# A change to a kernel

A Trainium2 kernel in raw Bass for eight cores. Each change is traced through the code before it is run; then its result is given, and at the end why.

## The inputs

From the reference program:

~~~python
D_MODEL = 1024
BATCH = 4
SEQ = 8192
DEPTH = 1
N_META = 16
ATT_HEAD_DIM = 128
ATT_HEADS = D_MODEL // ATT_HEAD_DIM
ATT_WIDTH = ATT_HEADS * ATT_HEAD_DIM
LRU_WIDTH = D_MODEL
LRU_BLOCK_DIM = 64
LRU_BLOCKS = LRU_WIDTH // LRU_BLOCK_DIM
MIX_WIDTH = ATT_WIDTH + LRU_WIDTH
IN_WIDTH = 4 * ATT_WIDTH + 2 * LRU_WIDTH
CONV_WIDTH = 4
LRU_C = 8.0
Q_BLOCK = 128
RMS_EPS = 1e-6
def setup_inputs(seed: int = 0) -> dict:
    key = jax.random.key(seed)
    ks = jax.random.split(key, 16)
    f32 = jnp.float32
    x = jax.random.normal(ks[0], (BATCH, SEQ, D_MODEL), f32)
    meta_tokens = jax.random.normal(ks[1], (N_META, D_MODEL), f32)
    pre_g = 1.0 + 0.02 * jax.random.normal(ks[2], (DEPTH, D_MODEL), f32)
    post_g = 1.0 + 0.02 * jax.random.normal(ks[3], (DEPTH, D_MODEL), f32)
    w_in = jax.random.normal(ks[4], (DEPTH, D_MODEL, IN_WIDTH), f32) * D_MODEL ** -0.5
    w_out = jax.random.normal(ks[5], (DEPTH, MIX_WIDTH, D_MODEL), f32) * MIX_WIDTH ** -0.5
    att_out_g = 1.0 + 0.02 * jax.random.normal(ks[6], (DEPTH, ATT_WIDTH), f32)
    lru_out_g = 1.0 + 0.02 * jax.random.normal(ks[7], (DEPTH, LRU_WIDTH), f32)
    conv_w = jax.random.normal(ks[8], (DEPTH, CONV_WIDTH, LRU_WIDTH), f32) * CONV_WIDTH ** -0.5
    conv_b = 0.1 * jax.random.normal(ks[9], (DEPTH, LRU_WIDTH), f32)
    gate_a_w = jax.random.normal(ks[10], (DEPTH, LRU_BLOCKS, LRU_BLOCK_DIM, LRU_BLOCK_DIM), f32) * LRU_BLOCK_DIM ** -0.5
    gate_a_b = 0.1 * jax.random.normal(ks[11], (DEPTH, LRU_WIDTH), f32)
    gate_x_w = jax.random.normal(ks[12], (DEPTH, LRU_BLOCKS, LRU_BLOCK_DIM, LRU_BLOCK_DIM), f32) * LRU_BLOCK_DIM ** -0.5
    gate_x_b = 0.1 * jax.random.normal(ks[13], (DEPTH, LRU_WIDTH), f32)
    a_c = jax.random.uniform(ks[14], (DEPTH, LRU_WIDTH), f32, 0.9, 0.999)
    a0 = a_c ** (1.0 / LRU_C)
    lru_lambda = jnp.log(a0) - jnp.log1p(-a0)
    return {"x": x, "meta_tokens": meta_tokens, "pre_g": pre_g, "post_g": post_g,
            "w_in": w_in, "w_out": w_out, "att_out_g": att_out_g, "lru_out_g": lru_out_g,
            "conv_w": conv_w, "conv_b": conv_b, "gate_a_w": gate_a_w, "gate_a_b": gate_a_b,
            "gate_x_w": gate_x_w, "gate_x_b": gate_x_b, "lru_lambda": lru_lambda}
~~~

## The kernel

This version passes the check below. Parts that the changes do not touch are left out, as marked.

~~~python
import numpy as np
import ml_dtypes
from contextlib import ExitStack
import concourse.bass as bass
import concourse.mybir as mybir
from concourse.bass_utils import run_bass_kernel_spmd
F32 = mybir.dt.float32
BF16 = mybir.dt.bfloat16
AF = mybir.ActivationFunctionType
ALU = mybir.AluOpType
D = 1024
NCH = 8
H = 8
N_META = 16
EPS = 1e-6
NV = 88
QSCALE = float(1.0 / np.sqrt(128.0))
def build(SEQ):
    NQ = SEQ // 256
    assert NQ % 8 == 0
    NG = NQ // 4
    NBK = 2 * NQ + 1
    TOK = NBK * 128
    MYT = NQ * 128
    tiles = [(b0, min(4, NBK - b0)) for b0 in range(0, NBK, 4)]
    NT = len(tiles)
    nc = bass.Bass("TRN2", target_bir_lowering=False)
    pe, act, dve, pool, sp = nc.tensor, nc.scalar, nc.vector, nc.gpsimd, nc.sync
    def sem(name):
        return nc.alloc_semaphore(name=name)
    xs_d = nc.dram_tensor("xs", [TOK, D], F32, kind="ExternalInput").ap()
    win_d = nc.dram_tensor("w_in", [D, 6 * D], F32, kind="ExternalInput").ap()
    wout_d = nc.dram_tensor("w_out", [2 * D, D], F32, kind="ExternalInput").ap()
    vecs_d = nc.dram_tensor("vecs", [128, NV], F32, kind="ExternalInput").ap()
    pg_d = nc.dram_tensor("pg_bc", [128, D], F32, kind="ExternalInput").ap()
    gw_d = nc.dram_tensor("gatew", [128, 2, NCH, 128], F32, kind="ExternalInput").ap()
    cbf_d = nc.dram_tensor("cbf", [128, 3, 128], BF16, kind="ExternalInput").ap()
    cf_d = nc.dram_tensor("cf32", [128, 2, 128], F32, kind="ExternalInput").ap()
    km_d = nc.dram_tensor("kmask", [128, 3], F32, kind="ExternalInput").ap()
    tm_d = nc.dram_tensor("tmask", [128, 256], F32, kind="ExternalInput").ap()
    y_d = nc.dram_tensor("y", [MYT, D], F32, kind="ExternalOutput").ap()
    KTs = nc.dram_tensor("KTs", [H, 128, TOK], BF16).ap()
    Vs = nc.dram_tensor("Vs", [H, TOK, 128], BF16).ap()
    As = nc.dram_tensor("As", [H, 128, MYT], BF16).ap()
    Qs = nc.dram_tensor("Qs", [H, 128, MYT], BF16).ap()
    Gs = nc.dram_tensor("Gs", [H, 128, MYT], BF16).ap()
    Ls = nc.dram_tensor("Ls", [NCH, 128, MYT], BF16).ap()
    win_v = win_d.rearrange("(c p) n -> p c n", p=128)
    wout_v = wout_d.rearrange("(c p) n -> p c n", p=128)
    Hq = nc.dram_tensor("Hq", [128, MYT], BF16).ap()
    prg_d = nc.dram_tensor("prg_bc", [128, D], F32, kind="ExternalInput").ap()
    vecs = nc.alloc_sbuf_tensor("vecs_s", [128, NV], F32)
    der = nc.alloc_sbuf_tensor("der_s", [128, 48], F32)
    cbf = nc.alloc_sbuf_tensor("cbf_s", [128, 3, 128], BF16)
    km = nc.alloc_sbuf_tensor("km_s", [128, 3], F32)
    tm = nc.alloc_sbuf_tensor("tm_s", [128, 256], F32)
    cst = nc.alloc_sbuf_tensor("cst_s", [128, 8], F32)
    onesb = nc.alloc_sbuf_tensor("onesb_s", [128, 2], BF16)
    rl = nc.alloc_sbuf_tensor("rl_s", [128, NQ], F32)
    ra = nc.alloc_sbuf_tensor("ra_s", [128, NQ], F32)
    tmp8 = nc.alloc_sbuf_tensor("tmp8_s", [128, 64], F32)
# ... lines 62 to 65 left out
    def agh(h):
        return der[:, 40 + h:41 + h]
    def conv_b(c):
        return vecs[:, 24 + c:25 + c]
    def conv_w(c, j):
        return vecs[:, 56 + c * 4 + j:57 + c * 4 + j]
    def s1(c):
        return der[:, c:c + 1]
    def s2(c):
        return der[:, 8 + c:9 + c]
    def hba(c):
        return der[:, 16 + c:17 + c]
    def hbx(c):
        return der[:, 24 + c:25 + c]
    def lgh(c):
        return der[:, 32 + c:33 + c]
    def my_blocks(b0, nb):
        return [bi for bi in range(nb) if (b0 + bi) % 2 == 0 and (b0 + bi) >= 2]
# ... lines 84 to 87 left out
    def const_sp():
        sp.dma_start(out=vecs[:], in_=vecs_d[:, :]).then_inc(s_ld0, 16)
        sp.dma_start(out=cbf[:], in_=cbf_d[:, :, :]).then_inc(s_ld0, 16)
        sp.dma_start(out=km[:], in_=km_d[:, :]).then_inc(s_ld0, 16)
        sp.dma_start(out=tm[:], in_=tm_d[:, :]).then_inc(s_ld0, 16)
    def const_pool():
        pool.memset(cst[:, 0:1], 1.0).then_inc(s_cst, 1)
        pool.memset(cst[:, 1:2], -0.5).then_inc(s_cst, 1)
        pool.memset(onesb[:], 1.0).then_inc(s_cst, 1)
        pool.wait_ge(s_cst, 3)
    def const_act():
        act.wait_ge(s_ld0, 64)
        act.activation(out=tmp8[:, 0:8], in_=vecs[:, 48:56], func=AF.Exp, scale=-1.0).then_inc(s_tmp8, 1)
        act.wait_ge(s_tmp8, 1)
        act.activation(out=tmp8[:, 8:16], in_=tmp8[:, 0:8], func=AF.Ln, bias=1.0).then_inc(s_tmp8, 1)
    def const_dve():
        dve.wait_ge(s_ld0, 64)
        dve.wait_ge(s_tmp8, 2)
        dve.tensor_scalar(out=der[:, 0:8], in0=tmp8[:, 8:16], scalar1=-4.0, scalar2=None, op0=ALU.mult).then_inc(s_der, 1)
        dve.tensor_scalar(out=der[:, 8:16], in0=tmp8[:, 8:16], scalar1=4.0, scalar2=None, op0=ALU.mult).then_inc(s_der, 1)
        dve.tensor_scalar(out=der[:, 16:32], in0=vecs[:, 32:48], scalar1=0.5, scalar2=None, op0=ALU.mult).then_inc(s_der, 1)
        dve.tensor_scalar(out=der[:, 32:40], in0=vecs[:, 16:24], scalar1=0.5, scalar2=None, op0=ALU.mult).then_inc(s_der, 1)
        dve.tensor_scalar(out=der[:, 40:48], in0=vecs[:, 8:16], scalar1=0.5, scalar2=None, op0=ALU.mult).then_inc(s_der, 1)
    const_sp()
    const_pool()
    const_act()
    const_dve()
    with ExitStack() as es:
        Wb = es.enter_context(nc.sbuf_tensor("Wb", [128, NCH, 6 * D], BF16))
        prg = es.enter_context(nc.sbuf_tensor("prg", [128, D], F32))
        GW = es.enter_context(nc.sbuf_tensor("GW", [128, 2, NCH, 128], BF16))
        Dg = es.enter_context(nc.sbuf_tensor("Dg", [128, NCH, 4, 128], BF16))
        xt = [es.enter_context(nc.sbuf_tensor(f"xt{i}", [128, D], F32)) for i in range(2)]
        ss = es.enter_context(nc.sbuf_tensor("ss", [128, 2, 3], F32))
        ub = [es.enter_context(nc.sbuf_tensor(f"ub{i}", [128, D], BF16)) for i in range(2)]
        uTs = [es.enter_context(nc.sbuf_tensor(f"uT{i}", [128, NCH, 4, 128], BF16)) for i in range(2)]
        kst = [es.enter_context(nc.sbuf_tensor(f"kst{i}", [128, 512], BF16)) for i in range(2)]
        vst = [es.enter_context(nc.sbuf_tensor(f"vst{i}", [128, 4, 128], BF16)) for i in range(2)]
        qst = [es.enter_context(nc.sbuf_tensor(f"qst{i}", [128, 256], BF16)) for i in range(2)]
        gst = [es.enter_context(nc.sbuf_tensor(f"gst{i}", [128, 256], BF16)) for i in range(2)]
        lst = [es.enter_context(nc.sbuf_tensor(f"lst{i}", [128, 256], BF16)) for i in range(2)]
        gt = es.enter_context(nc.sbuf_tensor("gt", [128, 256], F32))
        tgt = es.enter_context(nc.sbuf_tensor("tgt", [128, 256], F32))
        Gsg = es.enter_context(nc.sbuf_tensor("Gsg", [128, 4, 256], F32))
        xlb = es.enter_context(nc.sbuf_tensor("xlb", [128, NCH, 4 + 512], BF16))
        xc = es.enter_context(nc.sbuf_tensor("xc", [128, 512], F32))
        xcb = es.enter_context(nc.sbuf_tensor("xcb", [128, 512], BF16))
        trt = es.enter_context(nc.sbuf_tensor("trt", [128, 512], F32))
        tit = es.enter_context(nc.sbuf_tensor("tit", [128, 512], F32))
        tht = es.enter_context(nc.sbuf_tensor("tht", [128, 512], F32))
        At = es.enter_context(nc.sbuf_tensor("At", [128, 4, 512], F32))
        Vt = es.enter_context(nc.sbuf_tensor("Vt", [128, 4, 512], F32))
        T1 = es.enter_context(nc.sbuf_tensor("T1", [128, 4, 512], F32))
        Hc = [es.enter_context(nc.sbuf_tensor(f"Hc{i}", [128, 512], F32)) for i in range(2)]
        carry = es.enter_context(nc.sbuf_tensor("carry", [128, NCH], F32))
        hs2 = es.enter_context(nc.sbuf_tensor("hs2", [128, 256], F32))
        sqa = [es.enter_context(nc.sbuf_tensor(f"sqa{i}", [128, 256], F32)) for i in range(2)]
        sqs = es.enter_context(nc.sbuf_tensor("sqs", [128, 256], BF16))
        TP = es.enter_context(nc.psum_tensor("TP", [128, NCH, 128], BF16))
        PX = es.enter_context(nc.psum_tensor("PX", [128, 512], F32))
        PK = es.enter_context(nc.psum_tensor("PK", [128, 512], F32))
        PV = es.enter_context(nc.psum_tensor("PV", [128, 512], F32))
        PQ = es.enter_context(nc.psum_tensor("PQ", [128, 512], F32))
        PC = es.enter_context(nc.psum_tensor("PC", [128, 512], F32))
        PR = es.enter_context(nc.psum_tensor("PR", [128, 512], F32))
        PI = es.enter_context(nc.psum_tensor("PI", [128, 512], F32))
# ... lines 154 to 162 left out
        s_ub = sem("ub")
        s_tr = sem("tr")
        s_uT = sem("uT")
        s_px = sem("px")
        s_pq = sem("pq")
        s_pk = sem("pk")
        s_pga = sem("pga")
        s_pc = sem("pc")
        s_pv = sem("pvf")
        s_pgl = sem("pgl")
        s_pr = sem("pr")
        s_pi = sem("pi")
        s_xlb = sem("xlb")
        s_qev = sem("qev")
        s_kev = sem("kev")
        s_vev = sem("vev")
        s_ga = sem("ga")
        s_gmul = sem("gmul")
        s_tail = sem("tail")
        s_xc = sem("xc")
        s_xcb = sem("xcb")
        s_tgl = sem("tgl")
        s_gsg = sem("gsg")
        s_tr2 = sem("tanh_r")
        s_ti2 = sem("tanh_i")
        s_a = sem("a")
        s_th = sem("th")
        s_t1 = sem("t1")
        s_tm = sem("tmask")
        s_v2 = sem("v2")
        s_v3 = sem("v3")
        s_rt = sem("root")
        s_vb = sem("vb")
        s_scan = sem("scan")
        s_carry = sem("carry")
        s_h2 = sem("h2")
        s_hacc = sem("hacc")
        s_sqs = sem("sqs")
        s_lst = sem("lst")
        s_kst = [sem(f"kst{i}") for i in range(2)]
        s_vst = [sem(f"vst{i}") for i in range(2)]
        s_qst = [sem(f"qst{i}") for i in range(2)]
        s_gst = [sem(f"gst{i}") for i in range(2)]
        s_lout = [sem(f"lout{i}") for i in range(2)]
        s_sqo = sem("sqo")
        NS = NT * NCH
        QC, KC, VC, AC, XC, GC = (i * D for i in range(6))
        WORD = [(m, half) for half in range(2) for m in (XC, QC, KC, AC, VC, GC)]
        def weight_group(m, cc):
            return s_wg[WORD.index((m, cc // 4))]
        def tile_of(s):
            ti, cc = divmod(s, NCH)
            b0, nb = tiles[ti]
            mb = my_blocks(b0, nb)
            return ti, cc, b0, nb, mb, len(mb) * 128, (b0 + mb[0] - 2) // 2 * 128
        def v_unit(s):
            ti, cc, b0, nb, mb, QW, q0 = tile_of(s)
            bi, half = cc % 4, cc // 4
            if bi >= nb:
                return None
            return bi, half, 2 * b0 + half * nb + bi
        def next_blocks(s, at):
            ti, cc = divmod(s, NCH)
            if ti + 1 >= NT:
                return []
            return [4 * (ti + 1) + bi for bi in range(tiles[ti + 1][1]) if at[bi] == cc]
        SQ_AT, TR_AT = (0, 1, 3, 5), (1, 2, 4, 6)
        def mine(t, mb, nb):
            if len(mb) == 2:
                return t.rearrange("p (b t) -> p b t", b=4)[:, mb[0]:mb[0] + 3:2, :]
            return t[:, mb[0] * 128:(mb[0] + 1) * 128]
        def packed(t, mb):
            return t.rearrange("p (b t) -> p b t", b=2) if len(mb) == 2 else t
        def front_sp():
            def x_load(n):
                if n >= 2:
                    sp.wait_ge(s_ub, n - 1)
                sp.dma_start(out=xt[n % 2][:], in_=xs_d[n * 128:(n + 1) * 128, :]).then_inc(s_x[n % 2], 16)
            sp.dma_start(out=prg[:], in_=prg_d[:, :]).then_inc(s_prg, 16)
            for n in range(tiles[0][1] + 2):
                x_load(n)
            loaded = tiles[0][1] + 2
            for s in range(NS + 4):
                if s < NS:
                    ti, cc, b0, nb, mb, QW, q0 = tile_of(s)
                    for n in next_blocks(s, SQ_AT):
                        if n + 2 < NBK and n + 2 >= loaded:
                            x_load(n + 2)
                    sp.wait_ge(s_qev, s + 1)
                    sp.dma_start(out=Qs[cc, :, q0:q0 + QW], in_=qst[s % 2][:, :QW]).then_inc(s_qst[s % 2], 16)
                    sp.wait_ge(s_kev, s + 1)
                    sp.dma_start(out=KTs[cc, :, b0 * 128:b0 * 128 + nb * 128],
                                 in_=kst[s % 2][:, :nb * 128]).then_inc(s_kst[s % 2], 16)
                    sp.wait_ge(s_gmul, s + 1)
                    sp.dma_start(out=Gs[cc, :, q0:q0 + QW], in_=gst[s % 2][:, :QW]).then_inc(s_gst[s % 2], 16)
                    unit = v_unit(s)
                    if unit:
                        bi, half, v = unit
                        sp.wait_ge(s_vev, v + 1)
                        sp.dma_start(out=Vs.rearrange("h t d -> t h d")[(b0 + bi) * 128:(b0 + bi + 1) * 128,
                                                                        half * 4:(half + 1) * 4, :],
                                     in_=vst[v % 2][:, :, :]).then_inc(s_vst[v % 2], 16)
                p = s - 4
                if p >= 0:
                    ti, cc, b0, nb, mb, QW, q0 = tile_of(p)
                    sp.wait_ge(s_lst, p + 1)
                    sp.dma_start(out=Ls[cc, :, q0:q0 + QW], in_=lst[p % 2][:, :QW]).then_inc(s_lout[p % 2], 16)
                    if cc == NCH - 1:
                        sp.wait_ge(s_sqs, ti + 1)
                        sp.dma_start(out=Hq[:, q0:q0 + QW], in_=sqs[:, :QW]).then_inc(s_sqo, 16)
        def front_pool():
            for i, (m, half) in enumerate(WORD):
                pool.dma_start(out=Wb[:, :, m + half * 512:m + (half + 1) * 512],
                               in_=win_v[:, :, m + half * 512:m + (half + 1) * 512]).then_inc(s_wg[i], 16)
                if i == 0:
                    pool.dma_start(out=GW[:, :, :, :], in_=gw_d[:, :, :, :]).then_inc(s_gw, 16)
            def norm(n):
                t = ss[:, n % 2, :]
                pool.wait_ge(s_sq, n + 1)
                pool.tensor_scalar(out=t[:, 1:2], in0=t[:, 0:1], scalar1=1.0 / D, scalar2=EPS, op0=ALU.mult,
                                   op1=ALU.add).then_inc(s_ms, 1)
                pool.wait_ge(s_ms, n + 1)
                if n >= 2:
                    pool.wait_ge(s_ub, n - 1)
                pool.tensor_tensor(out=t[:, 2:3], in0=t[:, 1:2], in1=nhalf, op=ALU.pow).then_inc(s_rs, 1)
            for c in range(NCH):
                pool.memset(xlb[:, c, 0:4], 0.0).then_inc(s_zero, 1)
            pool.memset(carry[:, :], 0.0).then_inc(s_zero, 1)
            for n in range(tiles[0][1]):
                norm(n)
            for s in range(NS + 4):
                if s < NS:
                    ti, cc, b0, nb, mb, QW, q0 = tile_of(s)
                    TW = nb * 128
                    for n in next_blocks(s, SQ_AT):
                        norm(n)
                    pool.wait_ge(s_pc, s + 1)
                    pool.tensor_copy(out=xlb[:, cc, 1:4], in_=xlb[:, cc, TW + 1:TW + 4]).then_inc(s_tail, 1)
                p = s - 4
                if p >= 0:
                    ti, cc, b0, nb, mb, QW, q0 = tile_of(p)
                    TW = nb * 128
                    pool.wait_ge(s_scan, p + 1)
                    pool.tensor_copy(out=carry[:, cc:cc + 1], in_=Hc[p % 2][:, TW - 1:TW]).then_inc(s_carry, 1)
                    h = mine(Hc[p % 2][:, :], mb, nb)
                    if cc == 0:
                        if ti >= 2:
                            pool.wait_ge(s_sqs, ti - 1)
                        pool.tensor_tensor(out=packed(sqa[ti % 2][:, :QW], mb), in0=h, in1=h,
                                           op=ALU.mult).then_inc(s_h2, 1)
                    else:
                        pool.wait_ge(s_hacc, (NCH - 1) * ti + cc - 1)
                        pool.tensor_tensor(out=packed(hs2[:, :QW], mb), in0=h, in1=h, op=ALU.mult).then_inc(s_h2, 1)
                        pool.wait_ge(s_h2, p + 1)
                        pool.tensor_tensor(out=sqa[ti % 2][:, :QW], in0=sqa[ti % 2][:, :QW], in1=hs2[:, :QW],
                                           op=ALU.add).then_inc(s_hacc, 1)
                    if cc == NCH - 1:
                        pool.wait_ge(s_hacc, (NCH - 1) * (ti + 1))
                        if ti >= 1:
                            pool.wait_ge(s_sqo, 16 * ti)
                        pool.tensor_copy(out=sqs[:, :QW], in_=sqa[ti % 2][:, :QW]).then_inc(s_sqs, 1)
        def front_pe():
            pe.wait_ge(s_ld0, 64)
            def transposes(n):
                pe.wait_ge(s_ub, n + 1)
                if n >= 1:
                    pe.wait_ge(s_uT, n)
                for c in range(NCH):
                    m = pe.transpose(out=TP[:, c, :], in_=ub[n % 2][:, c * 128:(c + 1) * 128], identity=identb)
                m.then_inc(s_tr, 1)
            for n in range(tiles[0][1]):
                transposes(n)
            for s in range(NS):
                ti, cc, b0, nb, mb, QW, q0 = tile_of(s)
                TW = nb * 128
                uT = uTs[ti % 2]
                def wide(m, out):
                    if ti == 0 and cc % 4 == 0:
                        pe.wait_ge(weight_group(m, cc), 16)
                    for c in range(NCH):
                        rhs = uT[:, c, :nb, :].rearrange("p b t -> p (b t)") if nb == 4 else uT[:, c, 0, :]
                        i = pe.matmul(out[:, :TW], lhsT=Wb[:, c, m + cc * 128:m + (cc + 1) * 128], rhs=rhs,
                                      start=c == 0, stop=c == NCH - 1, skip_group_check=True)
                    return i
                def own(m):
                    if ti == 0 and cc % 4 == 0:
                        pe.wait_ge(weight_group(m, cc), 16)
                    for c in range(NCH):
                        rhs = uT[:, c, mb[0]:mb[0] + 3:2, :] if len(mb) == 2 else uT[:, c, mb[0], :]
                        i = pe.matmul(packed(PQ[:, :QW], mb), lhsT=Wb[:, c, m + cc * 128:m + (cc + 1) * 128], rhs=rhs,
                                      start=c == 0, stop=c == NCH - 1, skip_group_check=True)
                    return i
                if cc == 0:
                    pe.wait_ge(s_uT, b0 + nb)
                if s >= 1:
                    pe.wait_ge(s_xlb, s)
                wide(XC, PX).then_inc(s_px, 1)
                if s >= 1:
                    pe.wait_ge(s_gsg, s)
                own(QC).then_inc(s_pq, 1)
                if s >= 1:
                    pe.wait_ge(s_kev, s)
                wide(KC, PK).then_inc(s_pk, 1)
                pe.wait_ge(s_qev, s + 1)
                own(AC).then_inc(s_pga, 1)
                pe.wait_ge(s_xlb, s + 1)
                if s == 0:
                    pe.wait_ge(s_zero, 9)
                    pe.wait_ge(s_dg, 32)
                    pe.wait_ge(s_gw, 16)
                if s >= 1:
                    pe.wait_ge(s_xcb, s)
                if ti >= 1:
                    pe.wait_ge(s_tail, s - NCH + 1)
                for j in range(4):
                    i = pe.matmul(PC[:, :TW], lhsT=Dg[:, cc, j, :], rhs=xlb[:, cc, 1 + j:1 + j + TW], start=j == 0,
                                  stop=j == 3, skip_group_check=True)
                i.then_inc(s_pc, 1)
                unit = v_unit(s)
                if unit:
                    bi, half, v = unit
                    if ti == 0 and bi == 0:
                        pe.wait_ge(weight_group(VC, cc), 16)
                    if v >= 1:
                        pe.wait_ge(s_vev, v)
                    for c in range(NCH):
                        i = pe.matmul(PV[:, :], lhsT=uT[:, c, bi, :], rhs=Wb[:, c, VC + half * 512:VC + (half + 1) * 512],
                                      start=c == 0, stop=c == NCH - 1, skip_group_check=True)
                    i.then_inc(s_pv, 1)
                pe.wait_ge(s_gmul, s + 1)
                own(GC).then_inc(s_pgl, 1)
                for n in next_blocks(s, TR_AT):
                    transposes(n)
                pe.wait_ge(s_xcb, s + 1)
                if s >= 1:
                    pe.wait_ge(s_tr2, s)
                    pe.wait_ge(s_ti2, s)
                pe.matmul(PR[:, :TW], lhsT=GW[:, 0, cc, :], rhs=xcb[:, :TW], start=True, stop=True,
                          skip_group_check=True).then_inc(s_pr, 1)
                pe.matmul(PI[:, :TW], lhsT=GW[:, 1, cc, :], rhs=xcb[:, :TW], start=True, stop=True,
                          skip_group_check=True).then_inc(s_pi, 1)
        def front_act():
            def squares(n):
                act.wait_ge(s_x[n % 2], 16 * (n // 2 + 1))
                if n >= 2:
                    act.wait_ge(s_tr, n - 1)
                    act.wait_ge(s_rs, n - 1)
                act.activation(out=ub[n % 2][:], in_=xt[n % 2][:], func=AF.Square,
                               accum_out=ss[:, n % 2, 0:1]).then_inc(s_sq, 1)
            def evict(n):
                ti, bi = n // 4, n % 4
                act.wait_ge(s_tr, n + 1)
                if ti >= 2 and bi == 0:
                    act.wait_ge(s_pgl, NCH * (ti - 1))
                act.activation(out=uTs[ti % 2][:, :, bi, :], in_=TP[:, :, :], func=AF.Identity).then_inc(s_uT, 1)
            def roots(b):
                TW = tile_of(4 * b)[3] * 128
                act.wait_ge(s_v3, 4 * (b + 1))
                act.activation(out=Vt[:, :, :TW], in_=Vt[:, :, :TW], func=AF.Sqrt, scale=0.25).then_inc(s_rt, 1)
            for n in range(tiles[0][1]):
                squares(n)
# ... lines 424 to 426 left out
            for s in range(NS + 1):
                if s == NS:
                    roots(NS // 4 - 1)
                    break
                ti, cc, b0, nb, mb, QW, q0 = tile_of(s)
                TW = nb * 128
                act.wait_ge(s_px, s + 1)
                if ti >= 1:
                    act.wait_ge(s_tail, s - NCH + 1)
                act.activation(out=xlb[:, cc, 4:4 + TW], in_=PX[:, :TW], func=AF.Identity).then_inc(s_xlb, 1)
                act.wait_ge(s_pq, s + 1)
                if s >= 2:
                    act.wait_ge(s_qst[s % 2], 16 * (s // 2))
                act.activation(out=qst[s % 2][:, :QW], in_=PQ[:, :QW], func=AF.Identity, scale=QSCALE).then_inc(s_qev, 1)
                act.wait_ge(s_pk, s + 1)
                if s >= 2:
                    act.wait_ge(s_kst[s % 2], 16 * (s // 2))
                act.activation(out=kst[s % 2][:, :TW], in_=PK[:, :TW], func=AF.Identity).then_inc(s_kev, 1)
                if s % 4 == 0 and s >= 4:
                    roots(s // 4 - 1)
                act.wait_ge(s_pga, s + 1)
                if s >= 1:
                    act.wait_ge(s_gmul, s)
                act.activation(out=gt[:, :QW], in_=PQ[:, :QW], func=AF.Tanh, scale=0.5).then_inc(s_ga, 1)
                for n in next_blocks(s, SQ_AT):
                    squares(n)
                act.wait_ge(s_pgl, s + 1)
                if s >= 1:
                    act.wait_ge(s_gsg, s)
                act.activation(out=tgt[:, :QW], in_=PQ[:, :QW], func=AF.Tanh, scale=0.5).then_inc(s_tgl, 1)
                for n in next_blocks(s, TR_AT):
                    evict(n)
                act.wait_ge(s_pr, s + 1)
                if s >= 1:
                    act.wait_ge(s_th, s)
                act.activation(out=trt[:, :TW], in_=PR[:, :TW], func=AF.Tanh, scale=0.5, bias=hba(cc)).then_inc(s_tr2, 1)
                act.wait_ge(s_pi, s + 1)
                if s >= 1:
                    act.wait_ge(s_t1, s)
                act.activation(out=tit[:, :TW], in_=PI[:, :TW], func=AF.Tanh, scale=0.5, bias=hbx(cc)).then_inc(s_ti2, 1)
                act.wait_ge(s_tr2, s + 1)
                if s >= 4:
                    act.wait_ge(s_scan, s - 3)
                act.activation(out=At[:, s % 4, :TW], in_=trt[:, :TW], func=AF.Exp, scale=s1(cc),
                               bias=s1(cc)).then_inc(s_a, 1)
                if s >= 1:
                    act.wait_ge(s_v3, s)
                act.activation(out=tht[:, :TW], in_=trt[:, :TW], func=AF.Tanh, scale=s2(cc), bias=s2(cc)).then_inc(s_th, 1)
        def front_dve():
            def scaled(n):
                dve.wait_ge(s_rs, n + 1)
                dve.scalar_tensor_tensor(out=ub[n % 2][:], in0=xt[n % 2][:], scalar=ss[:, n % 2, 2:3], in1=prg[:, :],
                                         op0=ALU.mult, op1=ALU.mult).then_inc(s_ub, 1)
# ... lines 480 to 487 left out
            for s in range(NS + 4):
                r = s - 1
                if 0 <= r < NS:
                    ti, cc, b0, nb, mb, QW, q0 = tile_of(r)
                    TW = nb * 128
                    dve.wait_ge(s_ti2, r + 1)
                    dve.wait_ge(s_xc, r + 1)
                    if r >= 4:
                        dve.wait_ge(s_vb, r - 3)
                    dve.scalar_tensor_tensor(out=T1[:, r % 4, :TW], in0=tit[:, :TW], scalar=1.0, in1=xc[:, :TW],
                                             op0=ALU.add, op1=ALU.mult).then_inc(s_t1, 1)
                    dve.wait_ge(s_a, r + 1)
                    if r >= 4:
                        dve.wait_ge(s_scan, r - 3)
                    dve.tensor_tensor(out=Vt[:, r % 4, :TW], in0=At[:, r % 4, :TW], in1=At[:, r % 4, :TW],
                                      op=ALU.mult).then_inc(s_v2, 1)
                    if ti == 0:
                        dve.wait_ge(s_t1, r + 1)
                        dve.tensor_tensor(out=T1[:, r % 4, 0:256], in0=T1[:, r % 4, 0:256], in1=tm[:, :],
                                          op=ALU.mult).then_inc(s_tm, 1)
                    dve.wait_ge(s_v2, r + 1)
                    dve.wait_ge(s_th, r + 1)
                    dve.scalar_tensor_tensor(out=Vt[:, r % 4, :TW], in0=Vt[:, r % 4, :TW], scalar=1.0, in1=tht[:, :TW],
                                             op0=ALU.add, op1=ALU.mult).then_inc(s_v3, 1)
                if s < NS:
                    ti, cc, b0, nb, mb, QW, q0 = tile_of(s)
                    TW = nb * 128
                    dve.wait_ge(s_ga, s + 1)
                    if s >= 2:
                        dve.wait_ge(s_gst[s % 2], 16 * (s // 2))
                    dve.scalar_tensor_tensor(out=gst[s % 2][:, :QW], in0=gt[:, :QW], scalar=1.0, in1=PQ[:, :QW],
                                             op0=ALU.add, op1=ALU.mult).then_inc(s_gmul, 1)
                    dve.wait_ge(s_pc, s + 1)
                    if s >= 1:
                        dve.wait_ge(s_pi, s)
                    dve.tensor_scalar(out=xcb[:, :TW], in0=PC[:, :TW], scalar1=conv_b(cc), scalar2=None,
                                      op0=ALU.add).then_inc(s_xcb, 1)
                    if s >= 1:
                        dve.wait_ge(s_t1, s)
                    dve.tensor_scalar(out=xc[:, :TW], in0=PC[:, :TW], scalar1=conv_b(cc), scalar2=None,
                                      op0=ALU.add).then_inc(s_xc, 1)
                p = s - 4
                if p >= 0:
                    tip, cp, b0p, nbp, mbp, QWp, q0p = tile_of(p)
                    TWp = nbp * 128
                    dve.wait_ge(s_rt, p // 4 + 1)
                    dve.wait_ge(s_t1, p + 1)
                    if tip == 0:
                        dve.wait_ge(s_tm, p + 1)
                    dve.tensor_tensor(out=Vt[:, p % 4, :TWp], in0=T1[:, p % 4, :TWp], in1=Vt[:, p % 4, :TWp],
                                      op=ALU.mult).then_inc(s_vb, 1)
                if s < NS:
                    unit = v_unit(s)
# ... lines 541 to 545 left out
                        dve.tensor_copy(out=vst[v % 2][:, :, :],
                                        in_=PV[:, :].rearrange("p (h d) -> p h d", h=4)).then_inc(s_vev, 1)
                if p >= 0:
                    dve.wait_ge(s_vb, p + 1)
                    if tip >= 1:
                        dve.wait_ge(s_carry, p - NCH + 1)
                    else:
                        dve.wait_ge(s_zero, 9)
                    if p >= 2:
                        dve.wait_ge(s_h2, p - 1)
                        dve.wait_ge(s_lst, p - 1)
                    dve.tensor_tensor_scan(out=Hc[p % 2][:, :TWp], data0=At[:, p % 4, :TWp], data1=Vt[:, p % 4, :TWp],
                                           initial=carry[:, cp:cp + 1], op0=ALU.mult, op1=ALU.add).then_inc(s_scan, 1)
                if s < NS:
                    for n in next_blocks(s, SQ_AT):
                        scaled(n)
                if p >= 0:
                    dve.wait_ge(s_scan, p + 1)
                    dve.wait_ge(s_gsg, p + 1)
                    if p >= 2:
                        dve.wait_ge(s_lout[p % 2], 16 * (p // 2))
                    dve.scalar_tensor_tensor(out=packed(lst[p % 2][:, :QWp], mbp), in0=mine(Hc[p % 2][:, :], mbp, nbp),
                                             scalar=lgh(cp), in1=packed(Gsg[:, p % 4, :QWp], mbp), op0=ALU.mult,
                                             op1=ALU.mult).then_inc(s_lst, 1)
                if s < NS:
                    dve.wait_ge(s_tgl, s + 1)
                    if s >= 4:
                        dve.wait_ge(s_lst, s - 3)
                    dve.scalar_tensor_tensor(out=Gsg[:, s % 4, :QW], in0=tgt[:, :QW], scalar=1.0, in1=PQ[:, :QW],
                                             op0=ALU.add, op1=ALU.mult).then_inc(s_gsg, 1)
        front_sp()
        front_pool()
        front_pe()
        front_act()
        front_dve()
        NV2 = 2 * NBK
        for eng in (sp, pe, act, dve, pool):
            for i in range(2):
                eng.wait_ge(s_kst[i], 16 * (NS // 2))
                eng.wait_ge(s_qst[i], 16 * (NS // 2))
                eng.wait_ge(s_gst[i], 16 * (NS // 2))
                eng.wait_ge(s_lout[i], 16 * (NS // 2))
                eng.wait_ge(s_vst[i], 16 * (NV2 // 2))
            eng.wait_ge(s_sqo, 16 * NT)
            eng.wait_ge(s_pi, NS)
            eng.wait_ge(s_th, NS)
    with ExitStack() as es_outer:
        acc = es_outer.enter_context(nc.sbuf_tensor("acc", [128, MYT], F32))
        s_attg = sem("attg")
        s_acc = sem("acc")
        s_as = [[sem(f"as{a}{b}") for b in range(2)] for a in range(2)]
        with ExitStack() as es:
            KT = [es.enter_context(nc.sbuf_tensor(f"KT{i}", [128, TOK], BF16)) for i in range(2)]
            Vh = [es.enter_context(nc.sbuf_tensor(f"Vh{i}", [128, NBK, 128], BF16)) for i in range(2)]
            Qg = [[es.enter_context(nc.sbuf_tensor(f"Qg{a}{b}", [128, 512], BF16)) for b in range(2)] for a in range(2)]
            Gg = [[es.enter_context(nc.sbuf_tensor(f"Gg{a}{b}", [128, 512], BF16)) for b in range(2)] for a in range(2)]
            ast = [[es.enter_context(nc.sbuf_tensor(f"ast{a}{b}", [128, 512], BF16)) for b in range(2)] for a in range(2)]
            NE, NGB, NL, NR, NW = 6, 5, 3, 3, 3
            E = [es.enter_context(nc.sbuf_tensor(f"E{i}", [128, 2, 512], F32)) for i in range(NE)]
            Gb = [es.enter_context(nc.sbuf_tensor(f"Gb{i}", [128, 512], F32)) for i in range(NGB)]
            Lb = [es.enter_context(nc.sbuf_tensor(f"Lb{i}", [128, 2, 512], BF16)) for i in range(NL)]
            R = [es.enter_context(nc.sbuf_tensor(f"R{i}", [128, 512], F32)) for i in range(NR)]
            Wt = [es.enter_context(nc.sbuf_tensor(f"Wt{i}", [128, 2, 512], BF16)) for i in range(NW)]
            sqf = [es.enter_context(nc.sbuf_tensor(f"sqf{i}", [128, 512], F32)) for i in range(2)]
            Z = [es.enter_context(nc.psum_tensor(f"Z{i}", [128, 2, 512], F32)) for i in range(2)]
            C = [es.enter_context(nc.psum_tensor(f"C{i}", [128, 512], F32)) for i in range(2)]
            O = [es.enter_context(nc.psum_tensor(f"O{i}", [128, 512], F32)) for i in range(2)]
            cf = es.enter_context(nc.sbuf_tensor("cf_s", [128, 2, 128], F32))
# ... lines 614 to 657 left out
                def heads(h):
                    s = h % 2
                    sp.dma_start(out=KT[s][:], in_=KTs[h, :, :]).then_inc(s_kT[s], 16)
                    sp.dma_start(out=Vh[s][:, 0, :], in_=Vs[h, 0:128, :]).then_inc(s_vh[s], 16)
                    sp.dma_start(out=Vh[s][:, 1:, :].rearrange("p (s two) d -> p s (two d)", two=2),
                                 in_=Vs[h, 128:, :].rearrange("(s i two) d -> i s (two d)", i=128,
                                                              two=2)).then_inc(s_vh[s], 16)
                def queries(st, gn):
                    it = start_of[(st, gn)]
                    q0 = it["j0"] * 128
                    sp.dma_start(out=Qg[st][gn % 2][:], in_=Qs[it["h"], :, q0:q0 + 512]).then_inc(s_qg[st][gn % 2], 16)
                    sp.dma_start(out=Gg[st][gn % 2][:], in_=Gs[it["h"], :, q0:q0 + 512]).then_inc(s_gg[st][gn % 2], 16)
# ... lines 670 to 685 left out
            def att_pool():
                def square_sum(i):
                    it = its[i]
                    e, q0 = nend[i], it["j0"] * 128
                    pool.wait_ge(s_sq, e + 1)
                    if it["h"] == 0:
                        pool.tensor_copy(out=acc[:, q0:q0 + 512], in_=sqf[e % 2][:, :]).then_inc(s_acc, 1)
                    else:
                        pool.wait_ge(s_acc, e)
                        pool.tensor_tensor(out=acc[:, q0:q0 + 512], in0=acc[:, q0:q0 + 512], in1=sqf[e % 2][:, :],
                                           op=ALU.add).then_inc(s_acc, 1)
                for i in ends:
                    square_sum(i)
# ... lines 699 to 718 left out
                def suffix(i):
                    it = its[i]
                    c0, st = it["col0"], it["st"]
                    pe.wait_ge(s_l, i + 1)
                    if i >= 2:
                        pe.wait_ge(s_r, i - 1)
                    m = pe.matmul(C[st][:, c0:512], lhsT=trineg, rhs=Lb[i % NL][:, 0, c0:512], start=it["first"],
                                  stop=it["last"], skip_group_check=True)
                    if not it["last"]:
                        m = pe.matmul(C[st][:, c0:512], lhsT=trineg, rhs=Lb[i % NL][:, 1, c0:512], start=False, stop=False,
                                      skip_group_check=True)
                    m.then_inc(s_tri, 1)
                def rest(i):
                    it = its[i]
                    c0, st = it["col0"], it["st"]
                    if it["last"]:
                        return
                    pe.wait_ge(s_r, i + 1)
                    for par in range(2):
                        m = pe.matmul(C[st][:, c0:512], lhsT=restneg, rhs=Lb[i % NL][:, par, c0:512], start=False, stop=False,
                                      skip_group_check=True)
                    m.then_inc(s_rest, 1)
# ... lines 741 to 767 left out
            def att_act():
                def expz(i):
                    it = its[i]
                    c0 = it["col0"]
                    act.wait_ge(s_z, i + 1)
                    if i >= NE:
                        act.wait_ge(s_w, i - NE + 1)
                    if it["last"]:
                        act.activation(out=E[i % NE][:, 0, :], in_=Z[i % 2][:, 0, :], func=AF.Exp).then_inc(s_e, 1)
                    else:
                        act.activation(out=E[i % NE][:, :, c0:512], in_=Z[i % 2][:, :, c0:512],
                                       func=AF.Exp).then_inc(s_e, 1)
                def logs(i):
                    it = its[i]
# ... lines 782 to 788 left out
                    if it["last"]:
                        act.activation(out=Lb[i % NL][:, 0, :], in_=E[i % NE][:, 0, :], func=AF.Ln, bias=1.0,
                                       scale=km[:, 0:1]).then_inc(s_l, 1)
                    elif it["sb"] == 0:
                        act.activation(out=Lb[i % NL][:, :, c0:512], in_=E[i % NE][:, :, c0:512], func=AF.Ln, bias=1.0,
                                       scale=km[:, 1:2]).then_inc(s_l, 1)
                    else:
                        act.activation(out=Lb[i % NL][:, :, c0:512], in_=E[i % NE][:, :, c0:512], func=AF.Ln,
                                       bias=1.0).then_inc(s_l, 1)
                def decay(i):
                    it = its[i]
                    c0 = it["col0"]
                    act.wait_ge(s_tri, i + 1)
                    if i >= NR:
                        act.wait_ge(s_w, i - NR + 1)
                    act.activation(out=R[i % NR][:, c0:512], in_=C[it["st"]][:, c0:512], func=AF.Exp).then_inc(s_r, 1)
                def square(i):
                    it = its[i]
                    if not it["last"]:
                        return
                    e = nend[i]
                    act.wait_ge(s_pv, i + 1)
                    if e >= 2:
                        act.wait_ge(s_acc, e - 1)
                    act.activation(out=sqf[e % 2][:, :], in_=O[it["st"]][:, :], func=AF.Square).then_inc(s_sq, 1)
                for k in range(-4, n + 3):
                    if 0 <= k + 4 < n:
# ... lines 816 to 822 left out
            def att_dve():
                def mask(i):
                    it = its[i]
                    c0 = it["col0"]
                    if it["diag"]:
                        dve.wait_ge(s_e, i + 1)
                        dve.tensor_tensor(out=E[i % NE][:, :, c0:c0 + 128], in0=E[i % NE][:, :, c0:c0 + 128],
                                          in1=cf[:, :, :], op=ALU.mult).then_inc(s_em, 1)
                def second(i):
# ... lines 832 to 841 left out
                    dve.scalar_tensor_tensor(out=Gb[pi % NGB][:, c0:512], in0=E[i % NE][:, 0, c0:512], scalar=1.0,
                                             in1=E[i % NE][:, 1, c0:512], op0=ALU.add, op1=ALU.mult).then_inc(s_g, 1)
                def weight0(i):
                    it = its[i]
                    c0 = it["col0"]
                    dve.wait_ge(s_r, i + 1)
                    if i >= NW:
                        dve.wait_ge(s_pv, i - NW + 1)
                    if it["last"]:
                        dve.tensor_tensor(out=Wt[i % NW][:, 0, :], in0=E[i % NE][:, 0, :], in1=R[i % NR][:, :],
                                          op=ALU.mult).then_inc(s_w, 1)
                    else:
                        dve.tensor_tensor(out=Wt[i % NW][:, 0, c0:512], in0=E[i % NE][:, 0, c0:512],
                                          in1=R[i % NR][:, c0:512], op=ALU.mult)
                def weight1(i):
                    it = its[i]
                    if it["last"]:
                        return
                    c0, pi = it["col0"], npair[i]
                    dve.wait_ge(s_g, pi + 1)
                    dve.tensor_tensor(out=Wt[i % NW][:, 1, c0:512], in0=Gb[pi % NGB][:, c0:512], in1=R[i % NR][:, c0:512],
                                      op=ALU.mult).then_inc(s_w, 1)
                def group_end(i):
                    it = its[i]
                    if not it["last"]:
                        return
                    e, st, gn = nend[i], it["st"], it["gn"]
                    dve.wait_ge(s_sq, e + 1)
                    dve.wait_ge(s_gg[st][gn % 2], 16 * (gn // 2 + 1))
                    if gn >= 2:
                        dve.wait_ge(s_as[st][gn % 2], 16 * (gn // 2))
                    dve.scalar_tensor_tensor(out=ast[st][gn % 2][:, :], in0=O[st][:, :], scalar=agh(it["h"]),
                                             in1=Gg[st][gn % 2][:, :], op0=ALU.mult, op1=ALU.mult).then_inc(s_attg, 1)
# ... lines 875 to 897 left out
        with ExitStack() as es:
            Wo = es.enter_context(nc.sbuf_tensor("Wo", [128, 16, D], BF16))
            stage = [es.enter_context(nc.sbuf_tensor(f"stgO{i}", [128, 16, 512], F32)) for i in range(2)]
            la = [es.enter_context(nc.sbuf_tensor(f"la{i}", [128, H, 128], BF16)) for i in range(2)]
            lb = [es.enter_context(nc.sbuf_tensor(f"lb{i}", [128, NCH, 128], BF16)) for i in range(2)]
            accb = es.enter_context(nc.sbuf_tensor("accb", [128, MYT], BF16))
            hqb = es.enter_context(nc.sbuf_tensor("hqb", [128, MYT], BF16))
            pg = es.enter_context(nc.sbuf_tensor("pg_s", [128, D], F32))
# ... lines 906 to 909 left out
            xr = [es.enter_context(nc.sbuf_tensor(f"xr{i}", [128, D], F32)) for i in range(2)]
            yt = [es.enter_context(nc.sbuf_tensor(f"yt{i}", [128, D], F32)) for i in range(2)]
            ot = [es.enter_context(nc.sbuf_tensor(f"ot{i}", [128, D], F32)) for i in range(2)]
            junk = [es.enter_context(nc.sbuf_tensor(f"junkO{i}", [128, D], BF16)) for i in range(2)]
            ssy = es.enter_context(nc.sbuf_tensor("ssy", [128, 8], F32))
            YA = [[es.enter_context(nc.psum_tensor(f"YA{i}{hh}", [128, 512], F32)) for hh in range(2)] for i in range(2)]
            YL = [[es.enter_context(nc.psum_tensor(f"YL{i}{hh}", [128, 512], F32)) for hh in range(2)] for i in range(2)]
# ... lines 917 to 941 left out
                def load(j):
                    s = j % 2
                    if j >= 2:
                        sp.wait_ge(s_yl, 2 * (j - 1))
                        sp.wait_ge(s_ot, j - 1)
                    sp.dma_start(out=la[s][:, :, :],
                                 in_=As.rearrange("c p t -> p c t")[:, :, j * 128:(j + 1) * 128]).then_inc(s_la[s], 16)
                    sp.dma_start(out=lb[s][:, :, :],
                                 in_=Ls.rearrange("c p t -> p c t")[:, :, j * 128:(j + 1) * 128]).then_inc(s_lb[s], 16)
                    sp.dma_start(out=xr[s][:], in_=xs_d[(2 * j + 2) * 128:(2 * j + 3) * 128, :]).then_inc(s_xr[s], 16)
# ... lines 952 to 994 left out
            def out_act():
                act.wait_ge(s_stgO[1], 16)
                for c in range(16):
                    act.activation(out=Wo[:, c, 512:1024], in_=stage[1][:, c, :], func=AF.Identity).then_inc(s_coA, 1)
                for j in range(NQ):
                    s = j % 2
                    act.wait_ge(s_y2, 2 * (j + 1))
                    if j >= 2:
                        act.wait_ge(s_ry, j - 1)
                        act.wait_ge(s_sy, j - 1)
                    act.activation(out=junk[s][:], in_=yt[s][:], func=AF.Square,
                                   accum_out=ssy[:, s * 4:s * 4 + 1]).then_inc(s_sy, 1)
            def out_pool():
# ... lines 1008 to 1011 left out
                for j in range(NQ):
# ... lines 1013 to 1016 left out
                    pool.tensor_scalar(out=ssy[:, s * 4 + 1:s * 4 + 2], in0=ssy[:, s * 4:s * 4 + 1], scalar1=1.0 / D,
                                       scalar2=EPS, op0=ALU.mult, op1=ALU.add).then_inc(s_my, 1)
                    pool.wait_ge(s_my, j + 1)
                    pool.tensor_tensor(out=ssy[:, s * 4 + 2:s * 4 + 3], in0=ssy[:, s * 4 + 1:s * 4 + 2], in1=nhalf,
                                       op=ALU.pow).then_inc(s_ry, 1)
                    pool.wait_ge(s_on, j + 1)
                    pool.wait_ge(s_xr[s], 16 * (j // 2 + 1))
                    pool.tensor_tensor(out=ot[s][:], in0=ot[s][:], in1=xr[s][:], op=ALU.add).then_inc(s_ot, 1)
            def out_dve():
                dve.tensor_copy(out=accb[:, :], in_=acc[:, :]).then_inc(s_accb, 1)
                dve.wait_ge(s_ssa, 1)
                dve.tensor_scalar(out=ra[:, :], in0=YL[1][1][:, 0:NQ], scalar1=1.0 / D, scalar2=EPS, op0=ALU.mult,
                                  op1=ALU.add).then_inc(s_msa, 1)
                dve.wait_ge(s_ssl, 1)
                dve.tensor_scalar(out=rl[:, :], in0=YL[1][0][:, 0:NQ], scalar1=1.0 / D, scalar2=EPS, op0=ALU.mult,
                                  op1=ALU.add).then_inc(s_msa, 1)
                dve.wait_ge(s_stgO[0], 16)
                for c in range(16):
                    dve.tensor_copy(out=Wo[:, c, 0:512], in_=stage[0][:, c, :]).then_inc(s_coD, 1)
                for j in range(NQ):
# ... lines 1037 to 1043 left out
                    for hh in range(2):
# ... lines 1045 to 1050 left out
                        dve.scalar_tensor_tensor(out=yt[s][:, hh * 512:(hh + 1) * 512], in0=YL[s][hh][:, :],
                                                 scalar=rl[:, j:j + 1], in1=yt[s][:, hh * 512:(hh + 1) * 512],
                                                 op0=ALU.mult, op1=ALU.add).then_inc(s_y2, 1)
                    dve.wait_ge(s_ry, j + 1)
                    if j >= 2:
# ... lines 1056 to 1064 left out
def host_inputs(x, meta_tokens, pre_g, post_g, w_in, w_out, att_out_g, lru_out_g, conv_w, conv_b,
                gate_a_w, gate_a_b, gate_x_w, gate_x_b, lru_lambda):
    B, SEQ, _ = x.shape
    NQ = SEQ // 256
    NBK = 2 * NQ + 1
    TOK = NBK * 128
    f32 = np.float32
    bf = ml_dtypes.bfloat16
    def pc(v):
        return np.ascontiguousarray(np.asarray(v, f32).reshape(8, 128).T)
# ... lines 1075 to 1102 left out
    for core in range(2 * B):
# ... lines 1104 to 1119 left out
_CACHE = {}
def kernel(**inputs):
    x = np.asarray(inputs["x"])
    B, SEQ, _ = x.shape
    NQ = SEQ // 256
# ... lines 1125 to 1130 left out
    for core in range(2 * B):
# ... lines 1132 to 1137 left out
~~~

## The check

Each version is built for the chip and then run in the instruction-level simulator with its race detector on. The run must end, and the outputs must be finite and agree with the reference within bounds. A version can fail by a data race, a semaphore race, a deadlock, NaN or inf, wrong values, a read of memory that it has not written, or a refusal by the build. The simulator fills memory that was never written with NaN and refuses most reads of bytes that still belong to an earlier tile.

## Change 1, to the kernel above

~~~diff
--- before.py
+++ after.py
@@ -126,9 +126,10 @@
         qst = [es.enter_context(nc.sbuf_tensor(f"qst{i}", [128, 256], BF16)) for i in range(2)]
         gst = [es.enter_context(nc.sbuf_tensor(f"gst{i}", [128, 256], BF16)) for i in range(2)]
         lst = [es.enter_context(nc.sbuf_tensor(f"lst{i}", [128, 256], BF16)) for i in range(2)]
+        gar = es.enter_context(nc.sbuf_tensor("gar", [128, 256], F32))
         gt = es.enter_context(nc.sbuf_tensor("gt", [128, 256], F32))
         tgt = es.enter_context(nc.sbuf_tensor("tgt", [128, 256], F32))
-        Gsg = es.enter_context(nc.sbuf_tensor("Gsg", [128, 4, 256], F32))
+        Gsg = es.enter_context(nc.sbuf_tensor("Gsg", [128, 5, 256], F32))
         xlb = es.enter_context(nc.sbuf_tensor("xlb", [128, NCH, 4 + 512], BF16))
         xc = es.enter_context(nc.sbuf_tensor("xc", [128, 512], F32))
         xcb = es.enter_context(nc.sbuf_tensor("xcb", [128, 512], BF16))
@@ -182,6 +183,8 @@
         s_xc = sem("xc")
         s_xcb = sem("xcb")
         s_tgl = sem("tgl")
+        s_gar = sem("gar")
+        s_glr = sem("glr")
         s_gsg = sem("gsg")
         s_tr2 = sem("tanh_r")
         s_ti2 = sem("tanh_i")
@@ -358,7 +361,8 @@
                     pe.wait_ge(s_xlb, s)
                 wide(XC, PX).then_inc(s_px, 1)
                 if s >= 1:
-                    pe.wait_ge(s_gsg, s)
+                    pe.wait_ge(s_tgl, s)
+                    pe.wait_ge(s_glr, s)
                 own(QC).then_inc(s_pq, 1)
                 if s >= 1:
                     pe.wait_ge(s_kev, s)
@@ -389,7 +393,8 @@
                         i = pe.matmul(PV[:, :], lhsT=uT[:, c, bi, :], rhs=Wb[:, c, VC + half * 512:VC + (half + 1) * 512],
                                       start=c == 0, stop=c == NCH - 1, skip_group_check=True)
                     i.then_inc(s_pv, 1)
-                pe.wait_ge(s_gmul, s + 1)
+                pe.wait_ge(s_ga, s + 1)
+                pe.wait_ge(s_gar, s + 1)
                 own(GC).then_inc(s_pgl, 1)
                 for n in next_blocks(s, TR_AT):
                     transposes(n)
@@ -448,12 +453,16 @@
                 if s >= 1:
                     act.wait_ge(s_gmul, s)
                 act.activation(out=gt[:, :QW], in_=PQ[:, :QW], func=AF.Tanh, scale=0.5).then_inc(s_ga, 1)
+                act.activation(out=gar[:, :QW], in_=PQ[:, :QW], func=AF.Identity).then_inc(s_gar, 1)
                 for n in next_blocks(s, SQ_AT):
                     squares(n)
                 act.wait_ge(s_pgl, s + 1)
                 if s >= 1:
                     act.wait_ge(s_gsg, s)
                 act.activation(out=tgt[:, :QW], in_=PQ[:, :QW], func=AF.Tanh, scale=0.5).then_inc(s_tgl, 1)
+                if s >= 5:
+                    act.wait_ge(s_lst, s - 4)
+                act.activation(out=Gsg[:, s % 5, :QW], in_=PQ[:, :QW], func=AF.Identity).then_inc(s_glr, 1)
                 for n in next_blocks(s, TR_AT):
                     evict(n)
                 act.wait_ge(s_pr, s + 1)
@@ -512,10 +521,10 @@
                 if s < NS:
                     ti, cc, b0, nb, mb, QW, q0 = tile_of(s)
                     TW = nb * 128
-                    dve.wait_ge(s_ga, s + 1)
+                    dve.wait_ge(s_gar, s + 1)
                     if s >= 2:
                         dve.wait_ge(s_gst[s % 2], 16 * (s // 2))
-                    dve.scalar_tensor_tensor(out=gst[s % 2][:, :QW], in0=gt[:, :QW], scalar=1.0, in1=PQ[:, :QW],
+                    dve.scalar_tensor_tensor(out=gst[s % 2][:, :QW], in0=gt[:, :QW], scalar=1.0, in1=gar[:, :QW],
                                              op0=ALU.add, op1=ALU.mult).then_inc(s_gmul, 1)
                     dve.wait_ge(s_pc, s + 1)
                     if s >= 1:
@@ -565,14 +574,12 @@
                     if p >= 2:
                         dve.wait_ge(s_lout[p % 2], 16 * (p // 2))
                     dve.scalar_tensor_tensor(out=packed(lst[p % 2][:, :QWp], mbp), in0=mine(Hc[p % 2][:, :], mbp, nbp),
-                                             scalar=lgh(cp), in1=packed(Gsg[:, p % 4, :QWp], mbp), op0=ALU.mult,
+                                             scalar=lgh(cp), in1=packed(Gsg[:, p % 5, :QWp], mbp), op0=ALU.mult,
                                              op1=ALU.mult).then_inc(s_lst, 1)
                 if s < NS:
-                    dve.wait_ge(s_tgl, s + 1)
-                    if s >= 4:
-                        dve.wait_ge(s_lst, s - 3)
-                    dve.scalar_tensor_tensor(out=Gsg[:, s % 4, :QW], in0=tgt[:, :QW], scalar=1.0, in1=PQ[:, :QW],
-                                             op0=ALU.add, op1=ALU.mult).then_inc(s_gsg, 1)
+                    dve.wait_ge(s_glr, s + 1)
+                    dve.scalar_tensor_tensor(out=Gsg[:, s % 5, :QW], in0=tgt[:, :QW], scalar=1.0,
+                                             in1=Gsg[:, s % 5, :QW], op0=ALU.add, op1=ALU.mult).then_inc(s_gsg, 1)
         front_sp()
         front_pool()
         front_pe()
~~~

### Trace

1. The hunks in order:
 - Phase one gains `gar` [128,256] F32, and `Gsg` goes from 4 to 5 slots.
 - Semaphores `s_gar` and `s_glr` are new.
 - PE before `own(QC)`: `s_gsg >= s` becomes `s_tgl >= s` and `s_glr >= s`.
 - PE before `own(GC)`: `s_gmul >= s+1` becomes `s_ga` and `s_gar >= s+1`.
 - ACT copies PQ to `gar` after the AC tanh, and PQ to `Gsg[:, s % 5]` after the GC tanh, with `s_lst >= s-4` from s=5.
 - DVE's `gst` product reads `gar` instead of PQ and waits on `s_gar`.
 - DVE's `lst` indexes `p % 5`. The gate product works in place on `Gsg[:, s % 5]` and waits on `s_glr`; its `s_tgl` and `s_lst` waits go.

2. Space. Bytes per partition in phase one before the change: Wb 98304, prg 4096, GW 4096, Dg 8192, xt 8192, ss 24, ub 4096, uT 16384, kst and vst 4096, qst, gst and lst 3072, gt and tgt 2048, Gsg 4096, xlb 8256, xc and xcb 3072, trt, tit and tht 6144, At, Vt and T1 24576, Hc 4096, carry 32, hs2, sqa and sqs 3584. The sum is 206456. The printed globals with NQ=32 are 352+192+768+12+1024+32+4+128+128+256 = 2896, giving 209352. The change adds 1024+1024, giving 211400. The Trainium skill puts usable SBUF at about 208 KiB, which is 212992. About 1592 bytes remain; lines 62 to 65 and 154 to 162 are left out, so the total is not fully formed. Nothing printed exceeds the limit.

3. Legality. Both new instructions are `act.activation` with Identity, from PSUM F32 into SBUF F32. ScalarE may read PSUM and write SBUF. The DVE products now take all operands from SBUF at partition 0. These are legal.

4. PQ itself. At step s the writers are QC, AC and GC. QC(s) waits for `s_tgl` and `s_glr >= s`, so both GC readers of s-1 are done. AC waits `s_qev >= s+1`, the only QC reader. GC waits `s_ga` and `s_gar >= s+1`, the only AC readers. DVE no longer touches PQ. At s=0 QC has no predecessor. PQ closes.

5. `gar` and `gt`. ACT rewrites both at s after `s_gmul >= s`, which means the DVE product of s-1 has read them. DVE waits `s_gar >= s+1`; `gt` was written just before on ACT's strict FIFO, with `gar` completing behind it. Each is written before its first read. Closed.

6. `Gsg`. At s=5 ACT writes slot 0 after `s_lst >= 1`, so lst(0) has read it. At s=9 it writes slot 4 after `s_lst >= 5`, so lst(4) is done. DVE's gsg(s) follows `s_glr >= s+1`, and `tgt` precedes that on ACT. `tgt` is rewritten only after `s_gsg >= s`. Could this wait hang? ACT at s needs lst(s-5), which DVE issues in trip s-1, before gsg(s-1). That trip needs nothing from ACT's copy at s. No cycle here.

7. What else did the removed PE waits carry? On DVE, gsg(s-1) is last in trip s-1, so the old `s_gsg >= s` also told PE that every earlier DVE instruction of that trip had finished. The bank PC has two DVE readers per step:
 `dve.tensor_scalar(out=xcb[:, :TW], in0=PC[:, :TW], ...).then_inc(s_xcb, 1)`
 then `dve.tensor_scalar(out=xc[:, :TW], in0=PC[:, :TW], ...).then_inc(s_xc, 1)`.
 Before the next PC matmuls PE waits `s_xcb >= s`, which covers only the first. No printed PE line waits on `s_xc`. Does another chain order xc(s-1) before PC(s)?

8. Middle trip, s=9. ACT at step 8 waits `s_scan >= 5` before Exp. Scan(4) is issued by DVE in trip 8, behind xc(8). ACT's later `s_xlb` increment for step 9 follows that Exp, and PE waits `s_xlb >= 10` before PC(9). So xc(8) is ordered. The same chain holds for every s from 5 on, since the Exp wait exists at ACT steps s-1 >= 4. The last trips close as well.

9. First trips, s=1. PE's waits before PC(1) are `s_xlb >= 1`, `s_tgl >= 1`, `s_glr >= 1`, `s_kev >= 1`, `s_qev >= 2`, `s_xlb >= 2` and `s_xcb >= 1`.
 - ACT at step 0 waits on px, pq, pk, pga, pgl, pr, pi and its own tr2. Its `s_gmul`, `s_gsg`, `s_th`, `s_t1`, `s_scan` and `s_v3` waits are all guarded off at s=0.
 - `squares(4)` at step 0 needs `s_tr >= 3` and `s_rs >= 3`, from the prologue.
 - The PE work at step 0 needs only `s_xcb >= 1` from this DVE trip.
 - `s_ub` for block 4, which DVE raises after xc(0), is awaited by `transposes(4)` at step 1, after PC(1).
 - The `s_tail` wait starts at ti=1.
 None of these follows xc(0).

10. s=2 to 4. At ACT step 1, `s_gsg >= 1` covers xc(0) only. `s_t1 >= 1` and `s_v3 >= 1` come from the r=0 block, which DVE issues before xc(1). PE's `s_vev` wait at step 1 covers the V unit of trip 0. So xc(1) against PC(2) is open, and likewise xc(2) against PC(3) and xc(3) against PC(4); the scan wait first appears at ACT step 4. The old `s_gsg >= s` closed all four.

11. Could xcb's increment stand for xc? No: xc is a later instruction and still has to read PC when `s_xcb` rises. In time the gap is long, since PE runs PX, Q, K and AC in between, so values would probably be right. But no semaphore orders the PE write against the DVE read. The Trainium skill says a TensorE write and a VectorE read on one bank and quadrant must be guarded by semaphores.

12. Other things carried by the old waits. PR and PI wait on `s_tr2` and `s_ti2`; xcb is guarded by `s_pi`; PV is guarded by `s_vev`; TP by `s_uT`; uT by `s_pgl`. They do not lean on `s_gsg`. Lines 541 to 545 are left out but are DVE lines, and could not make PE wait.

13. The forecast: PQ, `gar` and the five slots hold, but the second reader of PC loses its order in steps 1 to 4. A detector that works on order reports PE's PC write at s=1 against DVE's `xc` read of s=0, on any schedule. One that needs overlap in time might stay silent, and the tight space is a lesser doubt. A data race is expected.

Verdict before the run: it fails with a data race (chance of passing: 17 in 100).

### Result

The version failed with a data race.

~~~text
PsumBankConflict: PSUM bank conflict (core 0): PE WRITE(PC) and the earlier DVE READ(PC) both use PSUM bank 5, partitions 0-31, and nothing orders them: the earlier instruction is DVE instruction #44 and engine PE is only synchronized with DVE instructions through #43.
Prior Instruction I-17314 : DVE TensorScalarPtr out=[dt.float32@xc_set:[[512, 128], [1, 512]]] in=[dt.float32@PC_set:[[512, 128], [1, 512]], dt.float32@vecs_s_set+24:[[88, 128], [1, 1]]] op0=AluOpType.add reverse0=False op1=AluOpType.bypass reverse1=False apply_transpose=False is_tensor_scalar_addr=False is_scalar_tensor_tensor=False is_tensor_tensor_scan=False negate_second_output=False  update:S[xc]++1
Current Instruction I-3168 :  PE Matmult out=[dt.float32@PC_set:[[512, 128], [1, 512]]] in=[dt.bfloat16@xlb_set+517:[[4128, 128], [1, 512]], dt.bfloat16@Dg_set+512:[[4096, 128], [1, 128]]] start_tensor_calc=True stop_tensor_calc=False tile_size=(128, 128) tile_position=(0, 0) 
~~~

## Trying a fix

Steps 7 and 9 of the trace found this fault. `Dg_set+512` and `xlb_set+517` mark the first PC matmul of s=1; PE knows DVE only through #43, while #44 is `xc` of s=0. PE must wait for the second PC reader, which follows `xcb` on DVE's queue.

~~~diff
--- before.py
+++ after.py
@@ -376,5 +376,5 @@
                     pe.wait_ge(s_gw, 16)
                 if s >= 1:
-                    pe.wait_ge(s_xcb, s)
+                    pe.wait_ge(s_xc, s)
                 if ti >= 1:
                     pe.wait_ge(s_tail, s - NCH + 1)
~~~

At every s from 1, `s_xc >= s` puts both DVE reads of PC in step s-1 before PE's new write. The `xc` instruction needs only `s_t1` from earlier work, so the wait closes no cycle. Space is unchanged, and the build already passed. PQ, `gar` and the five `Gsg` slots have their own waits. A second fault could still lie in an order that the removed waits carried through left-out lines, but the printed users show none. Chance of passing: 92 in 100.

The patched version passed the check.

The run confirms that `s_xc` gives PC's second reader an order, in simulation only; the patched version was not run on a chip. The patch cures the fault, adds no order beyond that read, and keeps all of change 1. The forecast's "needs only `s_t1` from earlier work" is false: `xc` also queues behind every earlier DVE wait, among them those on `s_gar`, `s_gst`, `s_pc` and `s_pi` in its own trip. These too are met by work before the new wait.

## Why change 1 failed

The deciding rule is the Trainium skill's: guard PSUM by semaphore per bank and quadrant. The missing order comes from the code. In the passing kernel `pe.wait_ge(s_gsg, s)` before `own(QC)` protected the second reader, because the gate product is last in each DVE trip.

On a chip a collision would raise an error and spoil data. However, PR, PI and 32 matmuls separate the awaited xcb from the overwrite, so an actual overlap is doubtful (not run).

The trace in hindsight. Steps 7 and 9 decided it. Recounted, the space sum of 211400 bytes, the scan chain from s=5 and the open pairs at s=1 to 4 all hold.

The result settles step 13's doubt: the detector objects to missing order alone, here at s=1. It also settles the space, since the program was built. The patched version keeps `gar`, the five slots and the PQ waits, so those closures stand in the simulator. The open pairs at s=2 to 4 were not reached by the failing run; the new wait covers them too. Nothing decisive rested on left-out lines.

To carry over. When a cross-engine wait is replaced because its named buffer has moved, list every earlier instruction on that engine which the old count also covered. For a PSUM bank with two readers, check that the writer's remaining waits cover both, directly or through a chain, especially in first trips where guarded waits are off.
